# A change to a kernel

A Trainium2 kernel in Tile for eight cores. Each change is traced through the code before it is run; then its result is given, and at the end why.

## The inputs

From the reference program:

~~~python
D_MODEL = 2048
BATCH = 1
SEQ = 256
DEPTH = 1
CTX_LEN = 256
GRID_W = 64
Q_BLOCK = 128
ROPE_THETA = 10000.0
EPS = 1e-6
ADA_CHUNKS = 6
A_HEADS = 16
A_KV_HEADS = 4
A_HEAD_DIM = 128
B_HEADS = 8
B_HEAD_DIM = 64
B_V_DIM = 2 * B_HEAD_DIM
A_Q = A_HEADS * A_HEAD_DIM
A_KV = A_KV_HEADS * A_HEAD_DIM
B_QK = B_HEADS * 2 * B_HEAD_DIM
B_V = B_HEADS * B_V_DIM
KV_WIDTH = 2 * A_KV + B_QK + B_V
IN_WIDTH = KV_WIDTH + A_Q + B_QK + 2 * D_MODEL
D_FF = -(-8 * D_MODEL // (3 * 256)) * 256
kernel_name = "hybrid_gqa_diffattn_prefix_dit_block"
_drawn_inputs = setup_float32
def setup_float32(seed: int = 0) -> dict:
    key = jax.random.key(0)
    ks = jax.random.split(key, 24)
    f32 = jnp.float32
    L = DEPTH
    def w(k, shape, fan_in, s=1.0):
        return jax.random.normal(k, shape, f32) * (s * fan_in ** -0.5)
    def gain(k, shape):
        return 1.0 + 0.05 * jax.random.normal(k, shape, f32)
    return {
        'x': jax.random.normal(ks[0], (BATCH, SEQ, D_MODEL), f32),
        'c': jax.random.normal(ks[1], (BATCH, D_MODEL), f32),
        'ctx': jax.random.normal(ks[2], (BATCH, CTX_LEN, D_MODEL), f32),
        'c_ctx': jax.random.normal(ks[3], (D_MODEL,), f32),
        'w_ada': w(ks[4], (L, D_MODEL, ADA_CHUNKS * D_MODEL), D_MODEL, 0.5),
        'b_ada': 0.02 * jax.random.normal(ks[5], (L, ADA_CHUNKS * D_MODEL), f32),
        'norm1_g': gain(ks[6], (L, D_MODEL)),
        'w_in': w(ks[7], (L, D_MODEL, IN_WIDTH), D_MODEL),
        'q_norm_a': gain(ks[8], (L, A_HEAD_DIM)),
        'k_norm_a': gain(ks[9], (L, A_HEAD_DIM)),
        'q_norm_b': gain(ks[10], (L, B_HEAD_DIM)),
        'k_norm_b': gain(ks[11], (L, B_HEAD_DIM)),
        'lam_q1': 0.1 * jax.random.normal(ks[12], (L, B_HEAD_DIM), f32),
        'lam_k1': 0.1 * jax.random.normal(ks[13], (L, B_HEAD_DIM), f32),
        'lam_q2': 0.1 * jax.random.normal(ks[14], (L, B_HEAD_DIM), f32),
        'lam_k2': 0.1 * jax.random.normal(ks[15], (L, B_HEAD_DIM), f32),
        'subln_g': gain(ks[16], (L, B_V_DIM)),
        'w_br_a': w(ks[17], (L, A_Q, D_MODEL), A_Q),
        'w_br_b': w(ks[18], (L, B_V, D_MODEL), B_V),
        'w_out': w(ks[19], (L, D_MODEL, D_MODEL), D_MODEL),
        'norm2_g': gain(ks[20], (L, D_MODEL)),
        'w_ff_gate': w(ks[21], (L, D_MODEL, D_FF), D_MODEL),
        'w_ff_up': w(ks[22], (L, D_MODEL, D_FF), D_MODEL),
        'w_ff_down': w(ks[23], (L, D_FF, D_MODEL), D_FF),
    }
def setup_float32(seed=0):
    import zlib
    import numpy as np
    out = dict(_drawn_inputs(seed))
    spreads = {}
    factors = {'norm1_g': 8.0,
     'q_norm_a': 8.0,
     'k_norm_a': 8.0,
     'q_norm_b': 8.0,
     'k_norm_b': 8.0,
     'lam_q1': 8.0,
     'lam_k1': 4.166,
     'lam_q2': 64.0,
     'lam_k2': 8.0,
     'subln_g': 7.505,
     'norm2_g': 3.681}
    for name, (base, spread) in spreads.items():
        noise = np.random.default_rng([zlib.crc32(name.encode()), seed]).standard_normal(out[name].shape)
        drawn = base * np.exp(spread * noise) if base else spread * noise
        out[name] = __import__('jax').numpy.asarray(drawn.astype(out[name].dtype))
    for name, factor in factors.items():
        out[name] = (out[name] * factor).astype(out[name].dtype)
    return out
def setup_inputs():
    return {k: jnp.asarray(v).astype(jnp.bfloat16) for k, v in setup_float32(0).items()}
~~~

## The kernel

This version passes the check below. Parts that the changes do not touch are left out, as marked.

~~~python
import math
import numpy as np
import ml_dtypes
import concourse.bass as bass
from concourse import mybir
BF = mybir.dt.bfloat16
F32 = mybir.dt.float32
F16 = mybir.dt.float16
AF = mybir.ActivationFunctionType
ALU = mybir.AluOpType
AX = mybir.AxisListType
C8 = ("core_a", "core_b", "hbm")
EPS = 1e-6
GROUPS = [list(range(8))]
LIMIT = 4
def input_shard_spec():
    return {
        "ctx": (None, C8, None),
        "w_br_a": (None, None, C8),
        "w_br_b": (None, None, C8),
        "w_out": (None, None, C8),
        "w_ff_gate": (None, None, C8),
        "w_ff_up": (None, None, C8),
        "w_ff_down": (None, C8, None),
    }
def _rope_tables():
    def ang(hd):
        nf = hd // 4
        freqs = (10000.0 ** (-np.arange(nf, dtype=np.float32) / nf)).astype(np.float32)
        row = np.repeat(np.arange(4, dtype=np.float32), 64)
        col = np.tile(np.arange(64, dtype=np.float32), 4)
        return np.concatenate([row[:, None] * freqs, col[:, None] * freqs], axis=-1)
    a, b = ang(128), ang(64)
    t = np.concatenate([np.cos(a), np.sin(a), np.cos(b), np.sin(b)], axis=-1).astype(np.float16)
    return np.ascontiguousarray(t.reshape(2, 128, 192).transpose(1, 0, 2))
def kernel(tc, ins, outs):
    nc = tc.nc
    V, A, P, T, S = nc.vector, nc.scalar, nc.gpsimd, nc.tensor, nc.sync
    SYNC = mybir.DependencyInfo(mybir.DependencyClass.Sync, mybir.DependencyReason.DATA)
    NOSYNC = mybir.DependencyInfo(mybir.DependencyClass.NoSync, mybir.DependencyReason.DATA)
    hist = []
    def wd(dst, src):
        d = S.dma_start(out=dst, in_=src)
        if len(hist) >= 8:
            tc.add_manual_dep(d.ins, hist[-LIMIT].ins.name, SYNC, reason="bound the loads in flight")
        hist.append(d)
        return d
# ... lines 48 to 51 left out
    with tc.sbuf_pool(name="cst", bufs=1) as cst, \
# ... lines 53 to 56 left out
        def bank(name="pb"):
            return psp.tile([128, 512], F32, tag="b", name=name)
        def bankp(name="pp"):
            return ppp.tile([128, 512], F32, tag="p", name=name)
        def bankb(name="pbb"):
            return psp.tile([128, 1024], BF, tag="b", name=name)
        def bankbp(name="ppb"):
            return ppp.tile([128, 1024], BF, tag="p", name=name)
        def bankh(name="pbh"):
            return psp.tile([128, 1024], F16, tag="b", name=name)
        def slot():
            return ring.tile([128, 4096], BF, tag="w", name="w")
        g1 = cst.tile([128, 8, 2, 2, 2], F32, name="g1")
        gg = cst.tile([128, 8, 2], F32, name="gg")
        bufA = cst.tile([128, 4144], BF, name="bufA")
        bufO = cst.tile([128, 8, 256], BF, name="bufO")
        bufB = cst.tile([128, 2, 8, 256], BF, name="bufB")
        hbuf = cst.tile([128, 8192], BF, name="hbuf")
        hT = hbuf[:, 0:4096].bitcast(F16).rearrange("p (k n) -> p k n", k=16)
        hcT = hbuf[:, 4096:8192].bitcast(F16).rearrange("p (k n) -> p k n", k=16)
        cg = bufA[:, 0:4096].bitcast(F16).rearrange("p (r k n) -> p r k n", r=8, k=16)
        xg = bufB[:].rearrange("p j r n -> p (j r n)").bitcast(F16).rearrange("p (r k n) -> p r k n", r=8, k=16)
        kvg = bufB[:].rearrange("p j r n -> p (j r n)").bitcast(F16).rearrange("p (r n) -> p r n", r=8)
        with tc.collective(replica_groups=GROUPS, shared_outs=[g1[:], gg[:], bufA[:], bufB[:], bufO[:]], sems=16) as cc:
            sem = list(cc.sems)
            def send(dst, src, pat="R p f -> S p R f", form="repeat", s=None):
                s = sem.pop(0) if s is None else s
                inc = cc.remote_dma_broadcast_einops(dst, src, remote_sem=s, **{form: pat})
                return lambda **k: cc.wait_inc(s, inc, acquire=[dst], **k)
            def bcast(*a, block=False, **k):
                send(*a, **k)(block_collective=block)
            sv = cst.tile([128, 128], BF, name="sv")
            tgb = cst.tile([128, 1024], F32, name="tgb")
# ... lines 90 to 92 left out
            sq2 = cst.tile([128, 2, 256], F32, name="sq2")
            sqb = cst.tile([128, 2, 256], BF, name="sqb")
            onec = cst.tile([128, 1], BF, name="onec")
            xst = sq2[:].rearrange("p j n -> p (j n)").bitcast(F16).rearrange("p (i k n) -> p i k n", i=2, k=16)
            scr = cst.tile([128, 2, 384], F32, name="scr")
            act = scr[:].rearrange("p t n -> p (t n)").bitcast(BF).rearrange("p (k n) -> p k n", k=6)
            TA = cst.tile([128, 2, 2, 2, 128], F32, name="TA")
            wl = TA[:].rearrange("p a b c d -> p (a b c d)").bitcast(BF).rearrange("p (k g c) -> p k g c", k=16, g=2)
            ident = cst.tile([128, 128], BF, name="ident")
            identh = cst.tile([128, 128], F16, name="identh")
            grp = cst.tile([128, 128], F32, name="grp")
            mhalf = cst.tile([128, 16], F32, name="mhalf")
            ones = cst.tile([128, 128], F32, name="ones")
            rope = scr[:].rearrange("p t n -> p (t n)")[:, 0:192].bitcast(F16).rearrange("p (t n) -> p t n", t=2)
            gv = cst.tile([1, 896], BF, name="gv")
            gq = cst.tile([128, 384], F32, name="gq")
            sg = cst.tile([128, 128], F32, name="sg")
            onesb = cst.tile([1, 128], BF, name="onesb")
            svT = cst.tile([128, 62], F32, name="svT")
            n1g = svT[:, 32:48]
            th = cst.tile([128, 32], F32, name="th")
            sc = cst.tile([128, 16, 2], F16, name="sc")
            A1 = cst.tile([128, 8, 2, 2], F32, name="A1")
            m1 = cst.tile([128, 2, 2, 2], F32, name="m1")
            xo = cst.tile([128, 2, 256], BF, name="xo")
            def warm(n, bk=bankp):
                pw_ = bk("warm")
                for _ in range(n):
                    T.matmul(pw_[:], identh[:], xst[:].rearrange("p i k n -> p (i k n)")[:, 0:512], start=True, stop=True)
# ... lines 122 to 125 left out
            def load_ada(ch, step=4):
                w = slot()[:, 0:4096].rearrange("p (k c) -> p k c", k=16)
                for k in range(0, 16, step):
                    wd(w[:, k:k + step, :], wada[:, k:k + step, bass.ds(pid * 256 + 2048 * ch, 256)])
                return w
# ... lines 131 to 136 left out
            def ada_mv(w, ch, out2):
                for j in range(2):
                    pm = bank("pm")
                    for k in range(16):
                        T.matmul(pm[:, 0:2], w[:, k, 128 * j:128 * j + 128], sc[:, k, :], start=(k == 0), stop=(k == 15))
                    e_ = V.tensor_scalar(out=out2[j], in0=pm[:, 0:2], scalar1=svT[:, 50 + 6 * j + ch:51 + 6 * j + ch], scalar2=None, op0=ALU.add)
                    m1_done.append(e_)
            win = ins["w_in"][0].rearrange("(k p) c -> p k c", p=128)
            SEGB = ((0, 128, 1024, "u"), (128, 128, 2048, "u"), (256, 128, 5120, "u"))
            SEGA = ((0, 256, 3072, "q"), (256, 128, 0, "h"))
            GT = (6144, 8192)
            def coff(base, kind):
                if kind == "q":
                    return pid * 256 + base
                if kind == "h":
                    return (pid >> 1) * 128 + (pid & 1) * 512 + base
                return pid * 128 + base
            wB, wA = {}, {}
            def load_wi(segs, dst, width, parts, kk):
                ds = []
                for k0, n in parts:
                    w = slot()[:, 0:n * width].rearrange("p (k c) -> p k c", k=n)
                    for a in range(0, n, kk):
                        m = min(kk, n - a)
                        for o, w_, base, kind in segs:
                            ds.append(wd(w[:, a:a + m, o:o + w_], win[:, k0 + a:k0 + a + m, bass.ds(coff(base, kind), w_)]))
                    for k in range(n):
                        dst[k0 + k] = w[:, k, :]
                return ds
            EN = mybir.EngineType
            with tc.manual_schedule(engines={EN.PE, EN.DVE, EN.Activation, EN.Pool, EN.SP}):
# ... lines 168 to 170 left out
                V.memset(onec[:], 1.0)
                A.dma_start(out=sv[0:16, :], in_=ins["c"][0].rearrange("(k p) -> k p", p=128))
                A.dma_start(out=sv[16:32, :], in_=ins["c_ctx"][:].rearrange("(k p) -> k p", p=128))
                A.dma_start(out=ident[:], in_=ident_d[:])
                A.dma_start(out=xc[:, 1, :], in_=ins["ctx"][0].rearrange("n (q d) -> (n q) d", q=4))
                A.activation(th[:, 0:1], mhalf[:, 0:1], AF.Tanh)
                P.dma_start(out=grp[:], in_=grp_d[:])
                P.dma_start(out=sv[32:48, :], in_=ins["norm1_g"][0].rearrange("(k p) -> k p", p=128))
                for nm, o, w_ in (('q_norm_a', 0, 128), ('k_norm_a', 128, 128), ('q_norm_b', 256, 64), ('k_norm_b', 320, 64), ('subln_g', 768, 128), ('lam_q1', 512, 64), ('lam_k1', 576, 64)):
                    P.dma_start(out=gv[:, o:o + w_], in_=ins[nm][:, :])
                V.tensor_copy(identh[:], ident[:])
                pv = bankb()
                T.transpose(pv[:, 0:32], sv[0:32, :], ident[0:32, 0:32])
                V.tensor_copy(svT[:, 0:32], pv[:, 0:32])
                A.activation(th[:], svT[:, 0:32], AF.Tanh, scale=0.5)
                ssq = cst.tile([128, 2], F32, name="ssq")
                jk = hbuf[:, 0:1024].bitcast(F32)
                jk2 = hbuf[:, 1024:2048].bitcast(F32)
                V.scalar_tensor_tensor(out=jk[:, 0:512], in0=xc[:, 0, :], scalar=1.0, in1=xc[:, 0, :], op0=ALU.mult, op1=ALU.mult, accum_out=ssq[:, 0:1])
                A.activation(jk2[:, 0:512], xc[:, 1, :], AF.Square, accum_out=ssq[:, 1:2])
                V.tensor_scalar(out=th[:], in0=th[:], scalar1=0.5, scalar2=0.5, op0=ALU.mult, op1=ALU.add)
                V.tensor_tensor(out=sc[:].rearrange("p k c -> p c k"), in0=th[:].rearrange("p (c k) -> p c k", c=2),
# ... lines 193 to 195 left out
                rsx = cst.tile([128, 2], F32, name="rsx")
                V.tensor_scalar(out=rsx[:], in0=psq[:, 0:2], scalar1=1.0 / 2048, scalar2=EPS, op0=ALU.mult, op1=ALU.add)
                P.tensor_tensor(out=rsx[:], in0=rsx[:], in1=mhalf[:, 0:2], op=ALU.pow)
                V.tensor_scalar(out=xcn[:, 0, :], in0=xc[:, 0, :], scalar1=rsx[:, 0:1], scalar2=None, op0=ALU.mult)
                A.activation(xcn[:, 1, :], xc[:, 1, :], AF.Copy, scale=rsx[:, 1:2])
                for i in range(2):
                    pt = bankh()
# ... lines 203 to 205 left out
                    if i == 0:
                        s0 = sem.pop(0)
                        inc0 = cc.remote_dma_broadcast_einops(xg.rearrange("p r k n -> p r (k n)"), xst[:, 0, :, :].rearrange("p k n -> p (k n)"),
                                                              remote_sem=s0, repeat="R p f -> S p R f")
                        for nm, o, w_ in (('lam_q2', 640, 64), ('lam_k2', 704, 64), ('k_norm_b', 384, 64)):
                            P.dma_start(out=gv[:, o:o + w_], in_=ins[nm][:, :])
                        pv2 = bankb()
                        T.transpose(pv2[:, 0:62], sv[0:62, :], ident[0:62, 0:62])
                        V.tensor_copy(svT[:, 32:62], pv2[:, 32:62])
                for ch in range(2):
                    ada_mv(wa[ch], ch, [m1[:, ch, j, :] for j in range(2)])
                inc0 += cc.remote_dma_broadcast_einops(g1[:].rearrange("p r a b c -> p r (a b c)"), m1[:].rearrange("p a b c -> p (a b c)"),
                                                       remote_sem=s0, repeat="R p f -> S p R f")
                warm(10)
                vpair = V.partition_id() & 6
                apair = A.partition_id() & 6
                dA = load_wi(SEGA, wA, 384, ((0, 8), ), 4)
                wA1 = slot()[:, 0:3072].rearrange("p (k c) -> p k c", k=8)
                for k in range(8):
                    wA[8 + k] = wA1[:, k, :]
                for a in (0, 4):
                    for o, w_, base, kind in SEGA:
                        wd(wA1[:, a:a + 4, o:o + w_], win[:, 8 + a:12 + a, bass.ds(coff(base, kind), w_)])
                    if a == 0:
                        S.dma_start(out=rope, in_=rope_d[:])
                for d in dA[:4]:
                    tc.add_manual_dep(d.ins, m1_done[-1].ins.name, SYNC, reason="the first exchanges go ahead of the loads")
                cc.wait_inc(s0, inc0, acquire=[g1[:], bufB[:]])
                V.scalar_tensor_tensor(out=A1[:], in0=g1[:, :, 1, :, :], scalar=1.0,
                                       in1=n1g.rearrange("p (r j) -> p r j", r=8).unsqueeze(3).to_broadcast([128, 8, 2, 2]),
                                       op0=ALU.add, op1=ALU.mult)
                def modulate(hdst, src, cond):
                    for k in range(16):
                        r, j = k // 2, k % 2
                        sca, shi = A1[:, r, j, cond:cond + 1], g1[:, r, 0, j, cond:cond + 1]
                        dst, s_ = hdst[:, k, :].rearrange("p (r n) -> p r n", r=8), src[:, :, k, :]
                        if k % 3 != 2:
                            last = V.tensor_scalar(out=dst, in0=s_, scalar1=sca, scalar2=shi, op0=ALU.mult, op1=ALU.add)
                        else:
                            lasta = A.activation(dst, s_, AF.Identity, bias=shi, scale=sca)
                    return last, lasta
                mods = modulate(hT, xg, 0)
                wait_c = send(cg.rearrange("p r k n -> p r (k n)"), xst[:, 1, :, :].rearrange("p k n -> p (k n)"))
                tc.add_manual_dep(cc.last_trigger.ins, dA[2].ins.name, SYNC, reason="the first loads go ahead of the exchange of ctx")
                for d in mods:
                    tc.add_manual_dep(cc.last_trigger.ins, d.ins.name, SYNC, reason="the buffer of x is free when ctx has come")
            load_wi(SEGB, wB, 384, ((0, 8), (8, 8)), 4)
            wgt = [slot()[:, 0:4096].rearrange("p (k c) -> p k c", k=16) for _ in range(2)]
            for ab in (0, 1):
                for k in range(0, 16, 4):
                    wd(wgt[ab][:, k:k + 4, :], win[:, k:k + 4, bass.ds(pid * 256 + GT[ab], 256)])
            own = cst.tile([128, 8], F32, name="own")
            S.dma_start(out=own[:], in_=own_d[:].rearrange("a p r -> p a r")[:, bass.ds(pid, 1), :].rearrange("p a r -> p (a r)"))
            wd(xo[:], ins["x"][0].rearrange("(t p) c -> p t c", p=128)[:, :, bass.ds(pid * 256, 256)])
            def wload(src, nk, step):
                w = slot()[:, 0:256 * nk].rearrange("p (k c) -> p k c", k=nk)
                for k in range(0, nk, step):
                    wd(w[:, k:k + step, :], src[0].rearrange("(k p) c -> p k c", p=128)[:, k:k + step, :])
                return w
            wba = wload(ins["w_br_a"], 16, 4)
            wbb = wload(ins["w_br_b"], 8, 4)
            for ch in (2, 3, 4):
                wa[ch] = load_ada(ch)
            wot = wload(ins["w_out"], 16, 2)
            qk = cst.tile([128, 2, 5, 128], F16, name="qk")
            kc = cst.tile([128, 2, 2, 128], F16, name="kc")
            vv = cst.tile([128, 4, 2, 128], BF, name="vv")
            kT = cst.tile([128, 2, 512], F16, name="kT")
            qT = cst.tile([128, 4, 256], F16, name="qT")
            P.memset(qT[:, 2:4, :], 0.0)
            oT = cst.tile([128, 3, 256], BF, name="oT")
            def f_tile(n, name):
                return tmp.tile([128, 384], F32, tag="f", bufs=7, name=name)[:, 0:n]
            def sums(parts, n, width, mid=None):
                sj = tmp.tile([128, 384], F32, tag="sj", bufs=2, name="sj")[:, 0:n * width]
                A.activation(sj, parts, AF.Square, scale=width ** -0.5)
                ms = tmp.tile([128, 4], F32, tag="ms", bufs=4, name="ms")
                V.reduce_sum(ms[:, 0:n], sj.rearrange("p (n w) -> p n w", n=n), axis=AX.X)
                V.tensor_scalar(out=ms[:, 0:n], in0=ms[:, 0:n], scalar1=EPS, scalar2=None, op0=ALU.add)
                rr = tmp.tile([128, 4], F32, tag="rr", bufs=6, name="rr")
                if mid is not None:
                    mid()
                P.tensor_tensor(out=rr[:, 0:n], in0=ms[:, 0:n], in1=mhalf[:, 0:n], op=ALU.pow)
                return rr
            ad = cst.tile([128, 4, 2, 2], F32, name="ad")
            gm = cst.tile([128, 2], F32, name="gm")
            A2 = cst.tile([128, 2], F32, name="A2")
            xso0 = cst.tile([128, 256], BF, name="xso0")
            xso1 = cst.tile([128, 262], BF, name="xso1")
            xso = [xso0[:].rearrange("p (j c) -> p j c", j=2), xso1[:, 0:258].rearrange("p (j c) -> p j c", j=2)]
            xoT = cst.tile([128, 2, 256], BF, name="xoT")
# ... lines 297 to 318 left out
            def amerge(t):
                pba = bank("pba")
                for j in range(2):
                    for r in range(8):
                        for hd in range(2):
                            T.matmul(pba[:, 128 * j:128 * j + 128], wba[:, 2 * r + hd, 128 * j:128 * j + 128], bA[:, t, r, hd, :],
                                     start=(r == 0 and hd == 0), stop=(r == 7 and hd == 1))
                ma = f_tile(256, "ma")
                V.scalar_tensor_tensor(out=ma.rearrange("p (j n) -> p j n", j=2), in0=tg[:, 0, :, 128 * t:128 * t + 128], scalar=1.0,
                                       in1=pba[:, 0:256].rearrange("p (j n) -> p j n", j=2), op0=ALU.add, op1=ALU.mult)
                mas.append(ma)
            def x_cols():
                pxo = bankb("pxo")
                for j in range(2):
                    for t in range(2):
                        T.transpose(pxo[:, 256 * j + 128 * t:256 * j + 128 * t + 128], xo[:, t, 128 * j:128 * j + 128], ident[:])
                A.copy(xoT[:].rearrange("p a b -> p (a b)"), pxo[:, 0:512])
# ... lines 336 to 348 left out
            G = steps()
            done = [0]
            def step():
                c_ = next(G, 9.0)
                done[0] += 1
                return c_
            def fill(us):
                while us > 0:
                    us -= step()
            def fill_to(n):
                while done[0] < n and step() < 9:
                    pass
            class Attn:
                def __init__(self, insts, vidx, bf, bb):
                    self.bf, self.bb = bf, bb
                    self.insts, self.vidx = insts, vidx
                    self.ps, self.nb, self.pr, self.sm, self.rc, self.st = [], [], [], [], {}, {}
                    self.pt, self.po = {}, {}
                def score(self):
                    for qt, inst in self.insts:
                        ps = self.bf("sc")
                        T.matmul(ps[:], qT[:, inst, 128 * qt:128 * qt + 128], kT[:, inst // 2, :], start=True, stop=True)
                        self.ps.append(ps)
                def soft(self, i):
                    nm = tmp.tile([128, 1], F32, tag="nm", bufs=8, name="nm")
                    V.tensor_reduce(out=nm[:], in_=self.ps[i][:], axis=AX.X, op=ALU.max, negate=True)
                    pr = tmp.tile([128, 512], BF, tag="pr", bufs=4, name="pr")
                    sm = tmp.tile([128, 1], F32, tag="sm", bufs=8, name="sm")
                    A.activation(pr[:], self.ps[i][:], AF.Exp, bias=nm[:], accum_out=sm[:])
                    self.pr.append(pr)
                    self.sm.append(sm)
                def recip(self, i):
                    rc = tmp.tile([128, 1], F32, tag="rc", bufs=8, name="rc")
                    V.reciprocal(rc[:], self.sm[i][:])
                    self.rc[i] = rc
                def trans(self, i):
                    self.pt[i] = self.bb("pT")
                    for m in range(4):
                        T.transpose(self.pt[i][:, m * 128:m * 128 + 128], self.pr[i][:, 128 * m:128 * m + 128], ident[:])
                def copy(self, i, eng):
                    st = tmp.tile([128, 512], BF, tag="st", bufs=4, name="st")
                    (V.tensor_copy if eng is V else A.copy)(st[:], self.pt[i][:, 0:512])
                    self.st[i] = st
                def out(self, i):
                    self.po[i] = self.bf("po")
                    for m in range(4):
                        T.matmul(self.po[i][:, 0:128], self.st[i][:, m * 128:m * 128 + 128], vv[:, m, self.vidx, :], start=(m == 0), stop=(m == 3))
            with tc.manual_schedule(engines={EN.PE, EN.DVE, EN.Activation, EN.Pool}):
                pA = [bank("pa") for _ in range(2)]
                pCA = [bank("pca") for _ in range(2)]
                def proj_A(k0, lat):
                    h_, pb, c0 = (hT, pA, 0) if lat else (hcT, pCA, 256)
                    for k in range(k0, k0 + 4):
                        for rt in range(2):
                            T.matmul(pb[rt][:, 0:384 - c0], h_[:, k, 128 * rt:128 * rt + 128], wA[k][:, c0:384], start=(k == 0), stop=(k == 15))
# ... lines 404 to 407 left out
                for o, w_, s_ in ((0, 128, 128 ** -0.5), (128, 128, 1.0), (256, 64, 64 ** -0.5), (320, 64, 1.0)):
                    V.tensor_scalar(out=gq[:, o:o + w_], in0=pgv[0][:, o:o + w_], scalar1=s_, scalar2=None, op0=ALU.mult)
                A.activation(sg[:], pgv[1][:, 256:384], AF.Copy, scale=0.8)
                T.matmul(pgv[1][:, 384:385], gv[:, 128:256], onesb[:, 0:1], start=True, stop=True)
                T.matmul(pgv[1][:, 385:386], gv[:, 320:448], onesb[:, 0:1], start=True, stop=True)
                TB = cst.tile([128, 2, 2, 2, 64], F32, name="TB")
                wait_c()
                modulate(hcT, cg, 1)
                def tables(tb, half, base, segs, rts=(0, 1)):
                    for rt in rts:
                        cosv, sinv = rope[:, rt, base:base + half], rope[:, rt, base + half:base + 2 * half]
                        for i, o in segs:
                            g_ = gq[:, o:o + 2 * half]
                            V.tensor_tensor(out=tb[:, rt, 0, i, :].rearrange("p (h d) -> p h d", h=2), in0=cosv.unsqueeze(1).to_broadcast([128, 2, half]),
                                            in1=g_.rearrange("p (h d) -> p h d", h=2), op=ALU.mult)
                            V.scalar_tensor_tensor(out=tb[:, rt, 1, i, 0:half], in0=sinv, scalar=-1.0, in1=g_[:, half:2 * half], op0=ALU.mult, op1=ALU.mult)
                            V.tensor_tensor(out=tb[:, rt, 1, i, half:2 * half], in0=sinv, in1=g_[:, 0:half], op=ALU.mult)
                tables(TA, 64, 0, ((0, 0), (1, 128)))
                lv = tmp.tile([128, 384], F32, tag="f", bufs=7, name="lv")[:, 0:256].rearrange("p (a b) -> p a b", a=4)
                V.tensor_copy(lv[:].rearrange("p a b -> p (a b)"), pgv[1][:, 0:256])
                gk = cst.tile([128, 2], F32, name="gk")
                V.tensor_copy(gk[:], pgv[1][:, 384:386])
                lp = tmp.tile([128, 384], F32, tag="f", bufs=7, name="lp")[:, 0:128].rearrange("p (a b) -> p a b", a=2)
                V.tensor_tensor(out=lp[:], in0=lv[:, 0:4:2, :], in1=lv[:, 1:4:2, :], op=ALU.mult)
                ls = cst.tile([128, 2], F32, name="ls")
                V.reduce_sum(ls[:], lp[:], axis=AX.X)
                A.activation(ls[:], ls[:], AF.Exp)
                nlam = cst.tile([128, 1], F32, name="nlam")
                V.tensor_tensor(out=nlam[:], in0=ls[:, 1:2], in1=ls[:, 0:1], op=ALU.subtract)
                V.tensor_scalar(out=nlam[:], in0=nlam[:], scalar1=-0.2, scalar2=None, op0=ALU.add)
                proj_A(4, 1)
                warm(4)
                for k0, lat in ((0, 0), (4, 0), (8, 1), (8, 0), (12, 1), (12, 0)):
                    proj_A(k0, lat)
                kvx = cst.tile([128, 4, 128], F16, name="kvx")
                for rt in range(2):
                    A.copy(kvx[:, 2 + rt, :], pA[rt][:, 256:384])
                for rt in range(2):
                    V.tensor_copy(kvx[:, rt, :], pCA[rt][:, 0:128])
                wait_kv = send(kvg, kvx[:].rearrange("p m d -> p (m d)"))
                msa = cst.tile([128, 8], F32, name="msa")
                rra = cst.tile([128, 8], F32, name="rra")
                def rope_A(x_, rts, tb_, shape):
                    t1a = f_tile(256, "t1a").rearrange("p (u d) -> p u d", u=2)
                    t2a = f_tile(256, "t2a").rearrange("p (u d) -> p u d", u=2)
                    V.tensor_tensor(out=t1a, in0=x_[0], in1=tb_(0, 0, 128), op=ALU.mult)
                    for h in range(2):
                        lo, hi = 64 * h, 64 * h + 64
                        V.tensor_tensor(out=t2a[:, :, lo:hi], in0=x_[1 + h], in1=tb_(1, lo, hi), op=ALU.mult)
                    x3 = f_tile(256, "x3").rearrange("p (u d) -> p u d", u=2)
                    V.tensor_tensor(out=x3, in0=t1a, in1=t2a, op=ALU.add)
                    return x3
                def pow_A(lo, hi):
                    V.tensor_scalar(out=msa[:, lo:hi], in0=msa[:, lo:hi], scalar1=EPS, scalar2=None, op0=ALU.add)
                    P.tensor_tensor(out=rra[:, lo:hi], in0=msa[:, lo:hi], in1=mhalf[:, 0:hi - lo], op=ALU.pow)
                def q_A(rt):
                    a3 = pA[rt][:, 0:256].rearrange("p (u d) -> p u d", u=2)
                    return rope_A((a3, a3[:, :, 64:128], a3[:, :, 0:64]), rt,
                                  lambda c, lo, hi: TA[:, rt, c, 0:1, lo:hi].to_broadcast([128, 2, hi - lo]), None)
                def sq_A(rt):
                    sj = tmp.tile([128, 384], F32, tag="sj", bufs=2, name="sj")
                    for u in range(2):
                        A.activation(sj[:, 0:128], pA[rt][:, 128 * u:128 * u + 128], AF.Square, scale=128 ** -0.5, accum_out=msa[:, 2 * rt + u:2 * rt + u + 1])
                sq_A(0)
                x31 = q_A(1)
# ... lines 473 to 475 left out
                for u in range(2):
                    A.activation(qk[:, 0, u, :], x30[:, u, :], AF.Copy, scale=rra[:, u:u + 1])
                tables(TB, 32, 128, ((0, 320), (1, 256)), (0,))
                V.tensor_tensor(out=qk[:, 1, 0:2, :], in0=x31, in1=rra[:, 2:4].unsqueeze(2).to_broadcast([128, 2, 128]), op=ALU.mult)
                wait_kv()
                fill(5.0)
                pkq = bankh("pkq")
                for rt in range(2):
                    for u in range(2):
                        T.transpose(pkq[:, 256 * u + 128 * rt:256 * u + 128 * rt + 128], qk[:, rt, u, :], identh[:])
                tables(TB, 32, 128, ((0, 320), (1, 256)), (1,))
                kvp = lambda e, w: kvg[:, bass.ds(e, 2), :][:, w, :].rearrange("p (m d) -> p m d", m=4)
                kraw = lambda e, m0, lo, hi: kvp(e, 0)[:, m0:m0 + 2, lo:hi]
                ksq = tmp.tile([128, 512], F32, tag="ksq", bufs=1, name="ksq")
                A.activation(ksq[:].rearrange("p (m d) -> p m d", m=4), kvp(apair, 0), AF.Square, scale=128 ** -0.5)
                A.copy(qT[:, 0:2, :].rearrange("p a b -> p (a b)"), pkq[:, 0:512])
                A.copy(vv[:, :, 0, :], kvp(apair, 1))
                V.reduce_sum(msa[:, 4:8], ksq[:].rearrange("p (m d) -> p m d", m=4), axis=AX.X)
                pow_A(4, 8)
                x3k = rope_A((kraw(vpair, 2, 0, 128), kraw(vpair, 2, 64, 128), kraw(vpair, 2, 0, 64)), None,
                             lambda c, lo, hi: TA[:, :, c, 1, lo:hi], None)
                V.tensor_tensor(out=qk[:, :, 2, :], in0=x3k, in1=rra[:, 6:8].unsqueeze(2).to_broadcast([128, 2, 128]), op=ALU.mult)
                V.tensor_tensor(out=kc[:, :, 0, :], in0=kraw(vpair, 0, 0, 128),
                                in1=rra[:, 4:6].unsqueeze(2).to_broadcast([128, 2, 128]), op=ALU.mult)
                fill(2.5)
                pka = bankh("pka")
                for rt in range(2):
                    T.transpose(pka[:, 256 + rt * 128:384 + rt * 128], qk[:, rt, 2, :], identh[:])
                for rt in range(2):
                    T.transpose(pka[:, rt * 128:rt * 128 + 128], kc[:, rt, 0, :], identh[:])
                V.tensor_scalar(out=kT[:, 0, 0:256], in0=pka[:, 0:256], scalar1=gk[:, 0:1], scalar2=None, op0=ALU.mult)
                A.copy(kT[:, 0, 256:512], pka[:, 256:512])
                fill_to(48)
                BA = Attn([(qt, hd) for qt in range(2) for hd in range(2)], 0, bank, bankb)
                sA, incA = sem.pop(0), []
                def heads(qt, mid=None):
                    poa = bankb("poa")
                    oas = []
                    for hd in range(2):
                        oa = tmp.tile([128, 128], BF, tag="oa", bufs=4, name="oa")
                        if hd == 0:
                            V.tensor_scalar(out=oa[:], in0=BA.po[2 * qt + hd][:, 0:128], scalar1=BA.rc[2 * qt + hd][:], scalar2=None, op0=ALU.mult)
                        else:
                            A.activation(oa[:], BA.po[2 * qt + hd][:, 0:128], AF.Copy, scale=BA.rc[2 * qt + hd][:])
                        oas.append(oa)
                    if mid:
# ... lines 522 to 525 left out
                    V.tensor_copy(oT[:, qt, :], poa[:, 0:256])
                    incA.append(cc.remote_dma_broadcast_einops(bufA[:, 2048 * qt:2048 * qt + 2048].rearrange("p (r b) -> p r b", r=8), oT[:, qt, :],
                                                               remote_sem=sA, repeat="R p f -> S p R f"))
                x4 = []
                sjs = [tmp.tile([128, 384], F32, tag="sj", bufs=2, name="sj")[:, 0:256] for _ in range(2)]
                ms = cst.tile([128, 16], F32, name="msb")
                rr = cst.tile([128, 16], F32, name="rrb")
                def rms_B(lo, hi):
                    V.tensor_scalar(out=ms[:, lo:hi], in0=ms[:, lo:hi], scalar1=EPS, scalar2=None, op0=ALU.add)
                    P.tensor_tensor(out=rr[:, lo:hi], in0=ms[:, lo:hi], in1=mhalf[:, 0:hi - lo], op=ALU.pow)
                def squares_B():
                    for rt in range(2):
                        x4.append(pB[rt][:, 0:384].rearrange("p (u s d) -> p u s d", u=3, s=2)[:, 0:3:2, :, :])
                    for rt in range(2):
                        A.activation(sjs[rt], x4[rt], AF.Square, scale=64 ** -0.5)
                        A.copy(vv[:, 2 + rt, 1, :], pB[rt][:, 128:256])
                def sums_B():
                    for rt in range(2):
                        V.reduce_sum(ms[:].rearrange("p (a b) -> p a b", a=2)[:, :, 2 * rt:2 * rt + 2], sjs[rt].rearrange("p (a s w) -> p a s w", a=2, s=2), axis=AX.X)
                    rms_B(0, 4)
                    rms_B(8, 12)
                xks = []
                def rows_B(rt):
                    t1 = f_tile(256, "t1").rearrange("p (u s d) -> p u s d", u=2, s=2)
                    t2 = f_tile(256, "t2").rearrange("p (u s d) -> p u s d", u=2, s=2)
                    V.tensor_tensor(out=t1, in0=x4[rt], in1=TB[:, rt, 0, :, :].unsqueeze(2).to_broadcast([128, 2, 2, 64]), op=ALU.mult)
                    for h in range(2):
                        lo, hi = 32 * h, 32 * h + 32
                        so, sh = 32 - 32 * h, 64 - 32 * h
                        V.tensor_tensor(out=t2[:, :, :, lo:hi], in0=x4[rt][:, :, :, so:sh], in1=TB[:, rt, 1, :, lo:hi].unsqueeze(2).to_broadcast([128, 2, 2, 32]), op=ALU.mult)
                    xks.append((t1, t2))
                def rows_B2(rt):
                    t1, t2 = xks[rt]
                    xk = f_tile(256, "xk")
                    (V if rt else P).tensor_tensor(out=xk, in0=t1.rearrange("p u s d -> p (u s d)"), in1=t2.rearrange("p u s d -> p (u s d)"), op=ALU.add)
                    xks[rt] = xk
                def scale_B(rt):
                    for u in range(2):
                        for s_ in range(2) if rt == 0 else ():
                            A.activation(qk[:, 0, 3 + u, 64 * s_:64 * s_ + 64], xks[0][:, 128 * u + 64 * s_:128 * u + 64 * s_ + 64], AF.Copy, scale=rr[:, 8 * u + s_:8 * u + s_ + 1])
                        if rt:
                            V.tensor_tensor(out=qk[:, 1, 3 + u, :].rearrange("p (s d) -> p s d", s=2), in0=xks[1][:, 128 * u:128 * u + 128].rearrange("p (s d) -> p s d", s=2),
                                            in1=rr[:, 8 * u + 2:8 * u + 4].unsqueeze(2).to_broadcast([128, 2, 64]), op=ALU.mult)
                sjc = f_tile(256, "sjc")
                def ctx_B():
                    for rt in range(2):
                        A.activation(sjc[:, 128 * rt:128 * rt + 128], pCB[rt][:, 0:128], AF.Square, scale=64 ** -0.5)
                def ctx_B2():
                    V.reduce_sum(ms[:, 4:8], sjc.rearrange("p (a w) -> p a w", a=4), axis=AX.X)
                    rms_B(4, 8)
                def ctx_B3():
                    for rt in range(2):
                        V.tensor_tensor(out=kc[:, rt, 1, :].rearrange("p (s d) -> p s d", s=2), in0=pCB[rt][:, 0:128].rearrange("p (s d) -> p s d", s=2),
                                        in1=rr[:, 4 + 2 * rt:6 + 2 * rt].unsqueeze(2).to_broadcast([128, 2, 64]), op=ALU.mult)
# ... lines 580 to 613 left out
                ctx_B3()
                cc.wait_inc(sA, sum(incA), acquire=[bufA[:, 0:4096]], block_collective=False)
                fill(1.2)
                pkq = bankh("pkq")
# ... lines 618 to 630 left out
                B = Attn([(qt, 2 + s) for qt in range(2) for s in range(2)], 1, bankp, bankbp)
                sB, incB = sem.pop(0), []
                def diff(g):
                    nl = tmp.tile([128, 1], F32, tag="nl", name="nl")
                    V.tensor_tensor(out=nl[:], in0=B.rc[2 * g + 1][:], in1=nlam[:], op=ALU.mult)
                    o0 = tmp.tile([128, 128], F32, tag="o0", name="o0")
                    V.tensor_scalar(out=o0[:], in0=B.po[2 * g][:, 0:128], scalar1=B.rc[2 * g][:], scalar2=None, op0=ALU.mult)
                    o1 = tmp.tile([128, 128], F32, tag="o1", name="o1")
                    V.scalar_tensor_tensor(out=o1[:], in0=B.po[2 * g + 1][:, 0:128], scalar=nl[:], in1=o0[:], op0=ALU.mult, op1=ALU.add)
                    so = tmp.tile([128, 1], F32, tag="so", name="so")
                    oj = tmp.tile([128, 128], F32, tag="oj", name="oj")
                    A.activation(oj[:], o1[:], AF.Square, scale=128 ** -0.5, accum_out=so[:])
                    return o1, so
                def diff_r(o1, so):
                    V.tensor_scalar(out=so[:], in0=so[:], scalar1=EPS, scalar2=None, op0=ALU.add)
                    ro = tmp.tile([128, 1], F32, tag="ro", name="ro")
                    P.tensor_tensor(out=ro[:], in0=so[:], in1=mhalf[:, 0:1], op=ALU.pow)
                    return o1, ro
                def send_B(g, o1, ro, f):
                    ob = tmp.tile([128, 128], BF, tag="ob", name="ob")
                    V.scalar_tensor_tensor(out=ob[:], in0=o1[:], scalar=ro[:], in1=sg[:], op0=ALU.mult, op1=ALU.mult)
                    fill(f)
                    pob = bankb("pob")
                    T.transpose(pob[:, 0:128], ob[:], ident[:])
                    A.copy(oT[:, 2, 128 * g:128 * g + 128], pob[:, 0:128])
                    incB.append(cc.remote_dma_broadcast_einops(bufO[:, :, 128 * g:128 * g + 128], oT[:, 2, 128 * g:128 * g + 128], remote_sem=sB, repeat="R p f -> S p R f"))
# ... lines 657 to 684 left out
                send_B(1, *d1, 0.9)
                cc.wait_inc(sB, sum(incB), acquire=[bufO[:]], block_collective=False)
                fill_to(10000)
                mg = cst.tile([128, 2, 2, 128], BF, name="mg")
                xn_ = cst.tile([128, 2, 2, 128], BF, name="xnew")
# ... lines 690 to 692 left out
                def merge(t):
                    pbb = bankp("pbb")
                    for j in range(2):
                        for r in range(8):
                            T.matmul(pbb[:, 128 * j:128 * j + 128], wbb[:, r, 128 * j:128 * j + 128], bufO[:, r, 128 * t:128 * t + 128], start=(r == 0), stop=(r == 7))
                    mb = f_tile(256, "mb")
                    V.scalar_tensor_tensor(out=mb.rearrange("p (j n) -> p j n", j=2), in0=tg[:, 1, :, 128 * t:128 * t + 128], scalar=1.0,
                                           in1=pbb[:, 0:256].rearrange("p (j n) -> p j n", j=2), op0=ALU.add, op1=ALU.mult)
                    sent4.append(V.tensor_tensor(out=mg[:, t, :, :].rearrange("p j n -> p (j n)"), in0=mas[t], in1=mb, op=ALU.add))
                    bcast(bufB[:, t, :, :], mg[:, t, :, :].rearrange("p j n -> p (j n)"))
# ... lines 703 to 726 left out
            onesh = cst.tile([128, 1], F16, name="onesh")
            P.memset(onesh[:], 1.0)
            gfin = gq[:].bitcast(F16).rearrange("p (a n) -> p a n", a=3)
            onesk = cst.tile([128, 128], BF, name="onesk")
            P.memset(onesk[:], 1.0)
            drs = cst.tile([128, 2, 2, 128], BF, name="drs")
            rB = cst.tile([128, 256], F32, name="rB")
            rBc = []
            scf = cst.tile([128, 16], F32, name="scf")
            P.tensor_copy(scf[:], sc[:, :, 0])
            e5 = bufA[:, 2048:4144].rearrange("p (r c) -> p r c", r=8)
            def row_sums():
# ... lines 739 to 744 left out
                ss2 = cst.tile([128, 2], F32, name="ss2")
                V.reduce_sum(ss2[:], e5[:, :, 258:262].bitcast(F32).rearrange("p r t -> p t r"), axis=AX.X)
                V.tensor_scalar(out=ss2[:], in0=ss2[:], scalar1=EPS, scalar2=None, op0=ALU.add)
                rs2 = cst.tile([128, 2], F32, name="rs2")
                P.tensor_tensor(out=rs2[:], in0=ss2[:], in1=mhalf[:, 0:2], op=ALU.pow)
                return rs2
            def make_rB(rs2):
                prs = bank("prs")
                for t in range(2):
                    V.tensor_scalar(out=drs[:, 0, t, :], in0=ident[:], scalar1=rs2[:, t:t + 1], scalar2=None, op0=ALU.mult)
                    V.scalar_tensor_tensor(out=drs[:, 1, t, :], in0=ident[:], scalar=rs2[:, t:t + 1], in1=drs[:, 0, t, :], op0=ALU.mult, op1=ALU.subtract)
                for i in range(2):
                    T.matmul(prs[:, 0:256], onesk[:], drs[:, i, :, :].rearrange("p t n -> p (t n)"), start=(i == 0), stop=(i == 1))
                rBc.append(V.tensor_copy(rB[:], prs[:, 0:256]))
# ... lines 759 to 762 left out
            for c0, nc_, per in ((0, 320, 6), (320, 384, 4)):
# ... lines 764 to 773 left out
                if c0 == 0:
                    for d in hist[-6:]:
                        tc.add_manual_dep(d.ins, sent4[1].ins.name, SYNC, reason="the exchange of the merged rows goes ahead of the loads")
                    n0 = len(hist)
            for d in hist[n0:n0 + 4]:
                tc.add_manual_dep(d.ins, sent5[1].ins.name, SYNC, reason="the exchange of the rows goes ahead of the loads")
            def ff_w(f, gu, k):
                if f == 5:
                    return wl[:, k, :, :].rearrange("p a b -> p (a b)")
                return wg[0, k][:, gu, 128 * f:128 * f + 128] if f < 2 else wg[320, k][:, gu, 128 * f - 256:128 * f - 128]
            V.memset(act[64:128, 5, :], 0.0)
            def ff_mm(fts, hooks={}):
                pg = {f: [(bank if f in (2, 5) else bankp)("pgu") for _ in range(2 if f < 5 else 1)] for f in fts}
                first = fts[0] == 0
                if len(fts) > 1:
# ... lines 789 to 794 left out
                    for i, (k0, n, w) in enumerate(lasts if first else ()):
                        c_ = (V.tensor_copy if i % 2 else A.copy)(wl[:, k0:k0 + n, :, :], w[:, :, :, 256:320])
                        tc.add_manual_dep(c_.ins, sqs[2 if i % 2 else 1].ins.name, NOSYNC, reason="the exchange of the rows goes ahead of the copies")
# ... lines 798 to 805 left out
            def ff_ev(pg):
                for f, pb in pg.items():
# ... lines 808 to 811 left out
                    bs = tmp.tile([128, 2], F32, tag="bs", bufs=4, name="bs")
# ... lines 813 to 841 left out
            def own_rows(t):
                for r in range(8):
                    A.activation(xm[:, t, r, :, :], xn_[:, t, :, :], AF.Copy, scale=own[:, r:r + 1])
            def gate_mv():
                pm = bank("pm")
                for j in range(2):
                    for a in range(3):
                        T.matmul(pm[:, j:j + 1], gfin[:, a, 128 * j:128 * j + 128], onesh[:], start=(a == 0), stop=(a == 2))
                gl = cst.tile([128, 2], F32, name="gl")
                V.tensor_tensor(out=gl[:], in0=pm[:, 0:2], in1=svT[:, 55:62:6], op=ALU.add)
                bcast(gg[:], gl[:])
# ... lines 853 to 878 left out
            fin = cst.tile([128, 2, 2, 128], BF, name="fin")
# ... lines 880 to 883 left out
                def mm(pd, s0, n, ks):
                    for c in range(s0, s0 + n):
                        for k in ks:
                            T.matmul(pd[:, 128 * (c - s0):128 * (c - s0) + 128], wdn[k // 2][:, k % 2, 1024 * h + 128 * c:1024 * h + 128 * c + 128],
                                     act[:, k, 128 * t:128 * t + 128], start=(c == s0 and k == 0), stop=(c == s0 + n - 1 and k == 4))
# ... lines 889 to 906 left out
            def scatter(t, hs):
                s_, inc = sem.pop(0), 0
                for h in hs:
                    inc += cc.remote_dma_broadcast_einops(bi[:, t, h, :, :], pT[:, t, h, :, :], remote_sem=s_, rearrange="R p S f -> S p R f")
                return lambda: cc.wait_inc(s_, inc, acquire=[bi[:, t, h, :, :] for h in hs], block_collective=False)
            def gather(t, hs, wait):
                wait()
                s_, inc = sem.pop(0), 0
                for h in hs:
                    pf = bank("pf")
                    for r in range(8):
                        T.matmul(pf[:, 0:128], bi[:, t, h, r, :], ident[:], start=(r == 0), stop=(r == 7))
                    (V.tensor_copy if t and h else A.copy)(fin[:, t, h, :], pf[:, 0:128])
                    inc += cc.remote_dma_broadcast_einops(bo[:, t, h, :, :], fin[:, t, h, :], remote_sem=s_, repeat="R p f -> S p R f")
                cc.wait_inc(s_, inc, acquire=[bo[:, t, h, :, :] for h in hs], block_collective=False)
            with tc.manual_schedule(engines={EN.PE}):
                for h in range(2):
# ... lines 924 to 935 left out
~~~

## The check

Each version is built for the chip and then run in the instruction-level simulator with its race detector on. The run must end, and the outputs must be finite and agree with the reference within bounds. A version can fail by a data race, a semaphore race, a deadlock, NaN or inf, wrong values, a read of memory that it has not written, or a refusal by the build. The simulator fills memory that was never written with NaN and refuses most reads of bytes that still belong to an earlier tile. Tile gives a tile its slot at its first write; tiles of one tag take their slots in the order in which the code first writes them, while other ready work may be reordered; a deadlock over slots is found when the kernel is built. The race detector takes semaphore waits and drains, with what follows from them, as order. Queue order serves between TensorE's matmuls and transposes, except in the row-tile case below; on another engine it does not order a compute instruction's write after an earlier compute instruction's read, whatever the distance. It also counts as data races, when nothing orders them, two engines on one PSUM bank and 32-partition quadrant, reads included; two matmuls from different row tiles of one tiling mode into one bank and quadrant; and two Pool instructions in which different Q7 cores both read or both write the same 16 partitions, the cores being counted from each operand's start partition. A wait on an engine's compute instruction covers its earlier compute instructions. Most reads of SBUF or PSUM bytes last written under another tensor's name are refused, padding included.

## Change 1, to the kernel above

~~~diff
--- before.py
+++ after.py
@@ -2,6 +2,7 @@
 import numpy as np
 import ml_dtypes
 import concourse.bass as bass
+from concourse.libnrt import PhysicalAddress, get_dma_mask_from_physical, logical_to_physical_core_id
 from concourse import mybir
 BF = mybir.dt.bfloat16
 F32 = mybir.dt.float32
@@ -217,8 +218,6 @@
                 inc0 += cc.remote_dma_broadcast_einops(g1[:].rearrange("p r a b c -> p r (a b c)"), m1[:].rearrange("p a b c -> p (a b c)"),
                                                        remote_sem=s0, repeat="R p f -> S p R f")
                 warm(10)
-                vpair = V.partition_id() & 6
-                apair = A.partition_id() & 6
                 dA = load_wi(SEGA, wA, 384, ((0, 8), ), 4)
                 wA1 = slot()[:, 0:3072].rearrange("p (k c) -> p k c", k=8)
                 for k in range(8):
@@ -444,7 +443,13 @@
                     A.copy(kvx[:, 2 + rt, :], pA[rt][:, 256:384])
                 for rt in range(2):
                     V.tensor_copy(kvx[:, rt, :], pCA[rt][:, 0:128])
-                wait_kv = send(kvg, kvx[:].rearrange("p m d -> p (m d)"))
+                s_kv, kvf = sem.pop(0), kvx[:].rearrange("p m d -> p (m d)")
+                for arm in tc.SwitchCoreId([EN.Pool], n=128):
+                    for lg in (arm.logical ^ 1, arm.logical):
+                        to = PhysicalAddress.from_phys(logical_to_physical_core_id(lg, arm.node_id_4, trn_type="TRN2"))
+                        mask = get_dma_mask_from_physical(arm.pa.phys, to.phys)
+                        cc.remote_dma(kvg[:, arm.logical % 2, :], kvf, remote_sem=s_kv, pid=to.pnc, routing_id=to.rid, dma_engine_mask=mask)
+                wait_kv = lambda: cc.wait_inc(s_kv, 2 * bin(mask).count("1"), acquire=[kvg[:, 0:2, :]])
                 msa = cst.tile([128, 8], F32, name="msa")
                 rra = cst.tile([128, 8], F32, name="rra")
                 def rope_A(x_, rts, tb_, shape):
@@ -484,18 +489,18 @@
                     for u in range(2):
                         T.transpose(pkq[:, 256 * u + 128 * rt:256 * u + 128 * rt + 128], qk[:, rt, u, :], identh[:])
                 tables(TB, 32, 128, ((0, 320), (1, 256)), (1,))
-                kvp = lambda e, w: kvg[:, bass.ds(e, 2), :][:, w, :].rearrange("p (m d) -> p m d", m=4)
-                kraw = lambda e, m0, lo, hi: kvp(e, 0)[:, m0:m0 + 2, lo:hi]
+                kvp = lambda w: kvg[:, w, :].rearrange("p (m d) -> p m d", m=4)
+                kraw = lambda m0, lo, hi: kvp(0)[:, m0:m0 + 2, lo:hi]
                 ksq = tmp.tile([128, 512], F32, tag="ksq", bufs=1, name="ksq")
-                A.activation(ksq[:].rearrange("p (m d) -> p m d", m=4), kvp(apair, 0), AF.Square, scale=128 ** -0.5)
+                A.activation(ksq[:].rearrange("p (m d) -> p m d", m=4), kvp(0), AF.Square, scale=128 ** -0.5)
                 A.copy(qT[:, 0:2, :].rearrange("p a b -> p (a b)"), pkq[:, 0:512])
-                A.copy(vv[:, :, 0, :], kvp(apair, 1))
+                A.copy(vv[:, :, 0, :], kvp(1))
                 V.reduce_sum(msa[:, 4:8], ksq[:].rearrange("p (m d) -> p m d", m=4), axis=AX.X)
                 pow_A(4, 8)
-                x3k = rope_A((kraw(vpair, 2, 0, 128), kraw(vpair, 2, 64, 128), kraw(vpair, 2, 0, 64)), None,
+                x3k = rope_A((kraw(2, 0, 128), kraw(2, 64, 128), kraw(2, 0, 64)), None,
                              lambda c, lo, hi: TA[:, :, c, 1, lo:hi], None)
                 V.tensor_tensor(out=qk[:, :, 2, :], in0=x3k, in1=rra[:, 6:8].unsqueeze(2).to_broadcast([128, 2, 128]), op=ALU.mult)
-                V.tensor_tensor(out=kc[:, :, 0, :], in0=kraw(vpair, 0, 0, 128),
+                V.tensor_tensor(out=kc[:, :, 0, :], in0=kraw(0, 0, 128),
                                 in1=rra[:, 4:6].unsqueeze(2).to_broadcast([128, 2, 128]), op=ALU.mult)
                 fill(2.5)
                 pka = bankh("pka")
~~~

### Trace

1. The diff, hunk by hunk.
 - The imports gain `PhysicalAddress`, `get_dma_mask_from_physical` and `logical_to_physical_core_id`.
 - `vpair` and `apair`, two register values on DVE and Activation, are removed.
 - `wait_kv = send(kvg, ...)`, a broadcast to all eight cores, becomes a `SwitchCoreId` on Pool. Each arm has two `cc.remote_dma` calls, to `arm.logical ^ 1` and to itself, into `kvg[:, arm.logical % 2, :]` with semaphore `s_kv`. The wait becomes `2 * bin(mask).count("1")` with `acquire=[kvg[:, 0:2, :]]`.
 - `kvp` and `kraw` lose their core argument and index slots 0 and 1 directly. Buffers involved: bufB (as `kvg`), `kvx`, one semaphore. No pool tag or PSUM bank changes.

2. Are the right bytes read from the slots? `coff(base, "h")` gives `(pid >> 1) * 128 + (pid & 1) * 512`. Core 0 therefore projects columns from 0 and core 1 from 512; core 6 from 384 and core 7 from 896. Even cores hold K of a head and odd cores its V. Before, `kvg[:, ds(pid & 6, 2)][:, 0]` was the even core's slot. Now the sender's parity picks the slot: core 6 writes slot 0 of cores 7 and 6, and core 7 writes slot 1 of cores 6 and 7. `kvp(0)` is K and `kvp(1)` is V on both. The shapes agree: `kvg[:, w, :]` is 512 fp16 and `kvx` is 4 × 128 = 512. This holds if `arm.logical` has the parity of the core's id, which `SwitchCoreId` is meant to give.

3. Does each core wait for the right count? Two transfers arrive on each core, its own and its partner's. `mask` keeps the value of the last arm's last pass, a transfer to self. The count is right if every mask has the same number of bits and each masked engine posts one increment. The Trainium skill says that a DMA's participating engines each post +1, but not what this mask gives between cores. Nothing printed contradicts the author's count, so it remains an uncertainty, not a finding.

4. Are the removed registers used elsewhere? `vpair` and `apair` occur in the printed code only in `kvp(apair, ...)` and `kraw(vpair, ...)`, all of which are rewritten. The new operands are static slices, legal for DVE and Activation, and these engines read them from SBUF.

5. Can the new write into bufB meet reads of `xg`, which has the same bytes? `modulate(hT, xg, 0)` reads `xg` on DVE and Activation. The trigger of the ctx exchange is given a Sync dependency on both of `mods`. A core that has passed `wait_c()` therefore knows that all eight cores finished reading `xg`. The send of `kvx` needs `pCA`, which needs `hcT`, which is written after `wait_c()`. So the partner's write follows the reads; the ctx exchange closes it.

6. Can the merged rows, `bcast(bufB[:, t, :, :], ...)`, hit `kvg` while some core still reads it? Every read of `kvg` feeds `qk`, `kc` or `vv`, hence the A heads, hence the send on `sA` to all cores. `amerge` consumes the result of `cc.wait_inc(sA, ...)`. That exchange is still all to all, so this reuse stays ordered.

7. What else did the removed broadcast order? It was a rendezvous of all eight cores: passing `wait_kv()` meant that each core had sent its `kvx`. A core's `kvx` comes partly from `V.tensor_copy(kvx[:, rt, :], pCA[rt][:, 0:128])`, and `pCA` needs the whole of `hcT` (k 0 to 15), which needs all the reads of `cg` in `modulate(hcT, cg, 1)`. So passing it meant that every core had finished with `cg`.

8. Who writes over `cg`? `cg = bufA[:, 0:4096]`, and `heads(qt)` sends `bufA[:, 2048 * qt:2048 * qt + 2048]` with `repeat="R p f -> S p R f"`, from each core into all eight. For qt = 0 that is bufA 0 to 2047, which under `cg`'s layout (512 elements per sender r) is r = 0 to 3; for qt = 1 it is r = 4 to 7. Core X writes its own r portion of that half in core Y's SBUF, 256 of the 2048 elements.

9. What now orders core X's write after core Y's reads of `cg`? Take X = 0 and Y = 5. Core 0 passes `wait_c()`, modulates, projects, sends `kvx` to 1 and 0, and passes `wait_kv()` with increments from 0 and 1 alone. It then runs attention A and sends `oT[:, 0, :]`. Core 5 has sent its part of ctx before reading `cg` at all: that trigger depends on `mods`, reads of `xg`, not on reads of `cg`. After `wait_c()` and before the `sA` sends, core 5's only message that shows its `cg` reads are done is its `kvx`, and that goes to 4 and 5. No chain leads from core 5's DVE and Activation reads to core 0's send.

10. Does something else close this? A local dependency on `bufA` in core 0 covers core 0's own reads only. A handshake by the receiver would cover it, but the manual dependency with the reason "the buffer of x is free when ctx has come" shows that the kernel orders reuse of shared buffers across cores itself. Is there another exchange between `wait_kv()` and `heads`? The printed lines there hold none; `fill` and `fill_to(48)` run `steps`, partly left out and not guessed at. The printed users of later exchanges (`gg`, bufO, bufB) come after `sA` is taken, and `gate_mv` is defined further on. A pair exchange leaves six cores unordered. In real time the attention work would usually hide it, but a detector that follows waits does not count time.

11. Weighing. The slot indices, operands and bufB reuse hold. The mask count is a lesser risk, of a hang. The certain fault on every schedule is the loss of the eight-way rendezvous: a remote write of attention A's rows into bufA is unordered with other pairs' reads of `cg`. The forecast is a data race on bufA.

Verdict before the run: it fails with a data race (chance of passing: 14 in 100).

### Result

The version failed with a data race.

~~~text
concourse.bass_interp.WorkerRaceCondition: Worker process crashed during simulation: 1 (exit code 1), 2 (exit code 1), 3 (exit code 1), 4 (exit code 1), 5 (exit code 1), 6 (exit code 1), 7 (exit code 1), 8 (exit code 1)
Worker 1 raised bass_rust.RaceCondition: Multi-core race on bufA_111: prior op issued by core 0, current op issued by core 3 (detected on core 0)
WRITE(bufA_111) without proper synchronization with prior op READ(bufA_111) which is core 0 Activation instruction #17, but this WRITE is only synchronized with core 0 Activation instructions through #13.
Prior Instruction I-434 : ACT Activation out=[dt.float16@hbuf_114_set+6144:[[8192, 128], [1, 256]]] in=[dt.float16@bufA_111_set+256:[[4144, 128], [512, 8], [1, 32]], dt.float32@g1_109_set+33:[[64, 128], [1, 1]], dt.float32@A1_137_set+17:[[32, 128], [1, 1]], 0] func=ActivationFunctionType.Identity  update:S[Activation_88]++1 layer=timed_kernel
Current Instruction I-1015 :  PL RemoteDMABroadcastHostgenTriggerAnt wait:S[DVE_88]>=114 out=[dt.bfloat16@bufA_111_set:[[4144, 128], [1, 2048]]] in=[dt.bfloat16@oT_392_set:[[768, 128], [1, 256]]] contiguous_bytes=512 remote_sem=104 remote_sem_name=collective_3_88 local_sem_update=SyncUpdate(sync_type='semaphore', id=139, ant_name='DMAHOSTGEN2_88', update_mode='sem-add-imm', update_value=16, update_reg=None) src_stride_d=0 src_stride_i=262144 src_stride_j=0 dst_stride_s=512 dst_stride_i=262144 dst_stride_j=0 dim_i=128 dim_j=1 dst_shared=False cce=0 cce_dtype=0 replica_group_size=8 port_peer_onl [cut]
Prior Instruction Traceback:
File "kernel.py", line 414, in kernel
modulate(hcT, cg, 1)
File "kernel.py", line 244, in modulate
lasta = A.activation(dst, s_, AF.Identity, bias=shi, scale=sca)
Current Instruction Traceback:
File "kernel.py", line 
~~~

## Trying a fix

Step 9 found this fault. The WRITE is `heads(0)` on core 3, from `oT` into `bufA`; the READ is core 0's Activation #17, `modulate(hcT, cg, 1)` at k=8. Core 3 is ordered only through #13. A repair needs all eight cores' `cg` reads before any `sA` send.

~~~diff
--- before.py
+++ after.py
@@ -451,4 +451,5 @@
                         cc.remote_dma(kvg[:, arm.logical % 2, :], kvf, remote_sem=s_kv, pid=to.pnc, routing_id=to.rid, dma_engine_mask=mask)
                 wait_kv = lambda: cc.wait_inc(s_kv, 2 * bin(mask).count("1"), acquire=[kvg[:, 0:2, :]])
+                wait_free = send(bufA[:, 4096:4128].bitcast(F16).rearrange("p (r n) -> p r n", r=8), kvx[:, 0, 0:4], s=s0)
                 msa = cst.tile([128, 8], F32, name="msa")
                 rra = cst.tile([128, 8], F32, name="rra")
@@ -513,4 +514,5 @@
                 fill_to(48)
                 BA = Attn([(qt, hd) for qt in range(2) for hd in range(2)], 0, bank, bankb)
+                wait_free(block_collective=True)
                 sA, incA = sem.pop(0), []
                 def heads(qt, mid=None):
~~~

A four-element token from `kvx` follows every `cg` read on its sender, and the blocking wait holds each `sA` send until all eight tokens arrive. Columns 4096 to 4127 lie outside `cg` and are rewritten only by the later `e5` exchange. Reusing `s0` spends no slot: its first wait is ordered before tokens by the ctx exchange. Risks are a second count on `s0`, the order of the Pool wait, and a hidden fault in the pair transfer. Chance of passing: 76 in 100.

The patched version passed the check.

The run confirms that eight tokens before the `sA` sends remove the race, and shows no fault in the second count on `s0`; it was not run on a chip. The patch cures the fault and keeps the pair transfer. It brings back a meeting of all eight cores, later than before the change, and Pool work queued behind the blocking wait waits too. "rewritten only by the later `e5` exchange" is likely, as that send is left out.

## Why change 1 failed

The deciding rule comes from the message (a write unsynchronized with a read) and from the code's dependences: a remote write into a reused buffer must follow the receiving core's last read of the bytes it overwrites. This send goes to all eight cores, so it must follow the `cg` reads of all eight.

Before the change the eight-way send of `kvx` protected these lines. The reads of `kvg` waited for all eight senders, and `oT` needs those reads.

A chip could be harmed: the Trainium skill (Trainium Architecture — The Big Picture) calls unsynced concurrent access to the same memory a real hazard, and a late core 0 could modulate overwritten ctx. Not run on a chip.

The trace in hindsight. The forecast was right. Steps 7 to 9 decided it: the lost eight-way rendezvous, `cg` in bufA, and no chain from another pair's reads to the send. The message confirms it with cores 0 and 3, where the trace used 0 and 5. Steps 5, 7 and 9 speak of a core passing `wait_c()` or `wait_kv()`: such a wait by default holds no engine, and this core's later accesses to the acquired buffer wait for the count. The argument stands because `hcT` needs the reads of `cg`, and `oT` those of `kvg`. Step 3's doubt about the mask count is settled for the simulator, since the patched version keeps `2 * bin(mask).count("1")`. Step 10 named the left-out `steps` without resting on it, and step 4 covered printed uses only. No second fault was named, and none showed in the patched version.

To carry over. When an all-core exchange is narrowed to fewer cores, list which later remote writes into reused shared buffers relied on it as a rendezvous, and check that each still follows the last read of those bytes on every core that it writes to.
